# Ordering of the second block's relative-position bias loads on the GpSimd queue against the first block's feed-forward phases and the token turns

A Trainium2 kernel in raw Bass, reviewed for correctness before it was run.

## The reference

~~~python
import jax, jax.numpy as jnp
from jax import lax
import numpy as np
D_MODEL = 2048
BATCH = 1
SEQ = 256
DEPTH = 1
MIX_WIDTH = D_MODEL
MLA_WIDTH = D_MODEL // 2
HGRN_WIDTH = MIX_WIDTH - MLA_WIDTH
MLA_HEADS = 8
MLA_V_DIM = MLA_WIDTH // MLA_HEADS
MLA_NOPE_DIM = 128
MLA_ROPE_DIM = 64
MLA_Q_RANK = D_MODEL // 4
MLA_KV_RANK = D_MODEL // 8
ROPE_BASE = 10000.0
Q_BLOCK = 128
HGRN_HEADS = 8
HGRN_KEY_DIM = 128
HGRN_VAL_DIM = HGRN_WIDTH // HGRN_HEADS
HGRN_QK_WIDTH = HGRN_HEADS * HGRN_KEY_DIM
HGRN_CHUNK = 64
D_FF = 4 * D_MODEL
NORM_EPS = 1e-6
N_MOD = 6
IN_WIDTH = MLA_Q_RANK + MLA_KV_RANK + MLA_ROPE_DIM + 3 * HGRN_QK_WIDTH + 2 * HGRN_WIDTH
def _in_proj_offsets():
    widths = (MLA_Q_RANK, MLA_KV_RANK, MLA_ROPE_DIM, HGRN_QK_WIDTH, HGRN_QK_WIDTH,
              HGRN_QK_WIDTH, HGRN_WIDTH, HGRN_WIDTH)
    return [int(o) for o in np.cumsum(widths)[:-1]]
def _rmsnorm(x, g):
    xf = x.astype(jnp.float32)
    y = xf * lax.rsqrt(jnp.mean(xf * xf, axis=-1, keepdims=True) + NORM_EPS)
    return (y * g.astype(jnp.float32)).astype(x.dtype)
def _rope_angles(positions):
    half = MLA_ROPE_DIM // 2
    inv_freq = ROPE_BASE ** (-jnp.arange(half, dtype=jnp.float32) / half)
    ang = positions.astype(jnp.float32)[..., None] * inv_freq
    return jnp.cos(ang), jnp.sin(ang)
def _apply_rope(x, cos, sin):
    x1, x2 = jnp.split(x.astype(jnp.float32), 2, axis=-1)
    return jnp.concatenate([x1 * cos - x2 * sin, x1 * sin + x2 * cos], axis=-1).astype(x.dtype)
def _mla(q_lat, kv_lat, k_rope, cos, sin, q_norm_g, kv_norm_g, w_uq, w_ukv):
    B, S, _ = q_lat.shape
    H = MLA_HEADS
    q = (_rmsnorm(q_lat, q_norm_g) @ w_uq).reshape(B, S, H, MLA_NOPE_DIM + MLA_ROPE_DIM)
    q_nope = q[..., :MLA_NOPE_DIM]
    q_rope = _apply_rope(q[..., MLA_NOPE_DIM:], cos[:, :, None, :], sin[:, :, None, :])
    kv = (_rmsnorm(kv_lat, kv_norm_g) @ w_ukv).reshape(B, S, H, MLA_NOPE_DIM + MLA_V_DIM)
    k_nope, v = kv[..., :MLA_NOPE_DIM], kv[..., MLA_NOPE_DIM:]
    k_rope = _apply_rope(k_rope, cos, sin)
    scale = (MLA_NOPE_DIM + MLA_ROPE_DIM) ** -0.5
    nb = S // Q_BLOCK
    def to_blocks(t):
        return t.reshape(B, nb, Q_BLOCK, *t.shape[2:]).swapaxes(0, 1)
    def attend(blk):
        qn, qr = blk
        s = (jnp.einsum('bqhd,bkhd->bhqk', qn, k_nope)
             + jnp.einsum('bqhr,bkr->bhqk', qr, k_rope))
        p = jax.nn.softmax(s.astype(jnp.float32) * scale, axis=-1).astype(v.dtype)
        return jnp.einsum('bhqk,bkhd->bqhd', p, v)
    o = lax.map(attend, (to_blocks(q_nope), to_blocks(q_rope)))
    return o.swapaxes(0, 1).reshape(B, S, H * MLA_V_DIM)
def _gla_chunkwise(q, k, v, log_f):
    B, S, H, Dk = q.shape
    Dv = v.shape[-1]
    n = S // HGRN_CHUNK
    def to_chunks(t):
        return t.reshape(B, n, HGRN_CHUNK, H, t.shape[-1]).transpose(1, 0, 3, 2, 4)
    qc, kc, vc = to_chunks(q), to_chunks(k), to_chunks(v)
    bc = jnp.cumsum(to_chunks(log_f), axis=3)
    mask = jnp.tril(jnp.ones((HGRN_CHUNK, HGRN_CHUNK), dtype=bool))[None, None, :, :, None]
    def step(state, inp):
        q_, k_, v_, b_ = inp
        rel = jnp.where(mask, b_[:, :, :, None, :] - b_[:, :, None, :, :], -jnp.inf)
        a = jnp.einsum('bhtd,bhsd,bhtsd->bhts', q_, k_, jnp.exp(rel))
        o = (jnp.einsum('bhts,bhse->bhte', a, v_)
             + jnp.einsum('bhtd,bhde->bhte', q_ * jnp.exp(b_), state))
        b_last = b_[:, :, -1:, :]
        state = (state * jnp.exp(b_last)[:, :, 0, :, None]
                 + jnp.einsum('bhsd,bhse->bhde', k_ * jnp.exp(b_last - b_), v_))
        return state, o
    state0 = jnp.zeros((B, H, Dk, Dv), jnp.float32)
    _, o = lax.scan(step, state0, (qc, kc, vc, bc))
    return o.transpose(1, 0, 3, 2, 4).reshape(B, S, H, Dv)
def _hgrn2_direction(q, f_logit, v, lb):
    f = lb + (1.0 - lb) * jax.nn.sigmoid(f_logit.astype(jnp.float32))
    return _gla_chunkwise(q.astype(jnp.float32), 1.0 - f, v.astype(jnp.float32), jnp.log(f))
def _lower_bound(lb_logits, layer):
    p = jax.nn.softmax(lb_logits.astype(jnp.float32), axis=0)
    return jnp.cumsum(p, axis=0)[layer].reshape(HGRN_HEADS, HGRN_KEY_DIM)
def _hgrn2_bidir(hq, f_fwd, f_bwd, hi, hg, lb_fwd, lb_bwd, norm_g):
    B, S, _ = hq.shape
    q = hq.reshape(B, S, HGRN_HEADS, HGRN_KEY_DIM)
    ff = f_fwd.reshape(B, S, HGRN_HEADS, HGRN_KEY_DIM)
    fb = f_bwd.reshape(B, S, HGRN_HEADS, HGRN_KEY_DIM)
    v = hi.reshape(B, S, HGRN_HEADS, HGRN_VAL_DIM)
    o_fwd = _hgrn2_direction(q, ff, v, lb_fwd)
    o_bwd = jnp.flip(_hgrn2_direction(jnp.flip(q, 1), jnp.flip(fb, 1), jnp.flip(v, 1), lb_bwd), 1)
    o = _rmsnorm(o_fwd + o_bwd, norm_g).reshape(B, S, HGRN_WIDTH)
    return (o * jax.nn.silu(hg.astype(jnp.float32))).astype(hq.dtype)
def first_inputs(seed: int = 0) -> dict:
    key = jax.random.key(seed)
    ks = jax.random.split(key, 24)
    f32 = jnp.float32
    def nrm(k, shape, fan_in, s=1.0):
        return jax.random.normal(k, shape, f32) * (s * fan_in ** -0.5)
    def gain(k, shape):
        return 1.0 + 0.05 * jax.random.normal(k, shape, f32)
    offs = jax.random.randint(ks[2], (BATCH, 1), 0, 1024, dtype=jnp.int32)
    positions = (jnp.arange(SEQ, dtype=jnp.int32)[None, :] + offs).astype(jnp.int32)
    return {
        "x": jax.random.normal(ks[0], (BATCH, SEQ, D_MODEL), f32),
        "c": jax.random.normal(ks[1], (BATCH, D_MODEL), f32),
        "positions": positions,
        "w_mod": nrm(ks[3], (DEPTH, D_MODEL, N_MOD * D_MODEL), D_MODEL, 0.5),
        "b_mod": 0.01 * jax.random.normal(ks[4], (DEPTH, N_MOD * D_MODEL), f32),
        "pre_mix_g": gain(ks[5], (DEPTH, D_MODEL)),
        "post_mix_g": gain(ks[6], (DEPTH, D_MODEL)),
        "pre_mlp_g": gain(ks[7], (DEPTH, D_MODEL)),
        "post_mlp_g": gain(ks[8], (DEPTH, D_MODEL)),
        "w_in": nrm(ks[9], (DEPTH, D_MODEL, IN_WIDTH), D_MODEL),
        "q_norm_g": gain(ks[10], (DEPTH, MLA_Q_RANK)),
        "kv_norm_g": gain(ks[11], (DEPTH, MLA_KV_RANK)),
        "w_uq": nrm(ks[12], (DEPTH, MLA_Q_RANK, MLA_HEADS * (MLA_NOPE_DIM + MLA_ROPE_DIM)), MLA_Q_RANK),
        "w_ukv": nrm(ks[13], (DEPTH, MLA_KV_RANK, MLA_HEADS * (MLA_NOPE_DIM + MLA_V_DIM)), MLA_KV_RANK),
        "hgrn_norm_g": gain(ks[14], (DEPTH, HGRN_VAL_DIM)),
        "hgrn_lb_logits_fwd": 0.1 * jax.random.normal(ks[15], (DEPTH + 1, HGRN_QK_WIDTH), f32),
        "hgrn_lb_logits_bwd": 0.1 * jax.random.normal(ks[16], (DEPTH + 1, HGRN_QK_WIDTH), f32),
        "w_out": nrm(ks[17], (DEPTH, MIX_WIDTH, D_MODEL), MIX_WIDTH),
        "w_up": nrm(ks[18], (DEPTH, D_MODEL, D_FF), D_MODEL),
        "w_down": nrm(ks[19], (DEPTH, D_FF, D_MODEL), D_FF),
    }
def first_block(x, c, positions, w_mod, b_mod, pre_mix_g, post_mix_g, pre_mlp_g, post_mlp_g,
              w_in, q_norm_g, kv_norm_g, w_uq, w_ukv, hgrn_norm_g, hgrn_lb_logits_fwd,
              hgrn_lb_logits_bwd, w_out, w_up, w_down):
    cos, sin = _rope_angles(positions)
    cond = jax.nn.silu(c)
    offsets = _in_proj_offsets()
    for layer in range(DEPTH):
        mod = (cond @ w_mod[layer] + b_mod[layer]).astype(x.dtype)
        shift_a, scale_a, gate_a, shift_m, scale_m, gate_m = [
            m[:, None, :] for m in jnp.split(mod, N_MOD, axis=-1)]
        h = _rmsnorm(x, pre_mix_g[layer]) * (1.0 + scale_a) + shift_a
        proj = h @ w_in[layer]
        q_lat, kv_lat, k_rope, hq, f_fwd, f_bwd, hi, hg = jnp.split(proj, offsets, axis=-1)
        attn_out = _mla(q_lat, kv_lat, k_rope, cos, sin, q_norm_g[layer], kv_norm_g[layer],
                        w_uq[layer], w_ukv[layer])
        rec_out = _hgrn2_bidir(hq, f_fwd, f_bwd, hi, hg,
                               _lower_bound(hgrn_lb_logits_fwd, layer),
                               _lower_bound(hgrn_lb_logits_bwd, layer), hgrn_norm_g[layer])
        mix = jnp.concatenate([attn_out, rec_out], axis=-1) @ w_out[layer]
        x = x + gate_a * _rmsnorm(mix, post_mix_g[layer])
        h = _rmsnorm(x, pre_mlp_g[layer]) * (1.0 + scale_m) + shift_m
        y = jnp.square(jax.nn.relu(h @ w_up[layer])) @ w_down[layer]
        x = x + gate_m * _rmsnorm(y, post_mlp_g[layer])
    return x
GRID_W = 64
WIN_R = 8
WIN_C = 16
ATTN_HEADS = 8
HEAD_DIM = 128
D_ATTN = ATTN_HEADS * HEAD_DIM
D_CONV = D_MODEL // 2
CONV_WIDTH = 31
CONV_PAD = CONV_WIDTH // 2
D_FF_2 = -(-8 * D_MODEL // (3 * 256)) * 256
EPS = 1e-6
IN_SPLITS = [D_ATTN, D_ATTN, D_ATTN, D_CONV, D_CONV, D_MODEL, D_MODEL]
N_IN = sum(IN_SPLITS)
def rms_norm(x, g):
    xf = x.astype(jnp.float32)
    y = xf * lax.rsqrt(jnp.mean(xf * xf, axis=-1, keepdims=True) + EPS) * g.astype(jnp.float32)
    return y.astype(x.dtype)
def layer_norm(x, g, b):
    xf = x.astype(jnp.float32)
    mu = jnp.mean(xf, axis=-1, keepdims=True)
    xc = xf - mu
    var = jnp.mean(xc * xc, axis=-1, keepdims=True)
    y = xc * lax.rsqrt(var + EPS) * g.astype(jnp.float32) + b.astype(jnp.float32)
    return y.astype(x.dtype)
def neighbourhood_attention(q, k, v, rpb):
    B, S, H, Dh = q.shape
    rows = S // GRID_W
    kr = min(WIN_R, rows)
    kc = min(WIN_C, GRID_W)
    qg = q.reshape(B, rows, GRID_W, H, Dh)
    kg = k.reshape(B, rows, GRID_W, H, Dh)
    vg = v.reshape(B, rows, GRID_W, H, Dh)
    col = jnp.arange(GRID_W)
    col_start = jnp.clip(col - kc // 2, 0, GRID_W - kc)
    col_idx = col_start[:, None] + jnp.arange(kc)[None, :]
    dc = col_idx - col[:, None]
    rpb_cols = rpb[:, :, dc + WIN_C - 1]
    scale = HEAD_DIM ** -0.5
    def one_row(r):
        r_start = jnp.clip(r - kr // 2, 0, rows - kr)
        kb = lax.dynamic_slice_in_dim(kg, r_start, kr, axis=1)
        vb = lax.dynamic_slice_in_dim(vg, r_start, kr, axis=1)
        kw = kb[:, :, col_idx]
        vw = vb[:, :, col_idx]
        qr = lax.dynamic_index_in_dim(qg, r, axis=1, keepdims=False)
        s = jnp.einsum('bwhd,biwjhd->bhwij', qr, kw).astype(jnp.float32) * scale
        dr = r_start + jnp.arange(kr) - r
        bias = jnp.transpose(rpb_cols[:, dr + WIN_R - 1], (0, 2, 1, 3))
        s = s + bias[None].astype(jnp.float32)
        p = jax.nn.softmax(s.reshape(B, H, GRID_W, kr * kc), axis=-1)
        p = p.reshape(B, H, GRID_W, kr, kc).astype(vw.dtype)
        return jnp.einsum('bhwij,biwjhd->bwhd', p, vw)
    out = lax.map(one_row, jnp.arange(rows))
    return jnp.transpose(out, (1, 0, 2, 3, 4)).reshape(B, S, H * Dh)
def conformer_conv(a, b, w_dw, b_dw, ln_g, ln_b, w_pw):
    z = a * jax.nn.sigmoid(b)
    z = lax.conv_general_dilated(
        z, w_dw[:, None, :].astype(z.dtype), window_strides=(1,),
        padding=[(CONV_PAD, CONV_PAD)],
        dimension_numbers=('NWC', 'WIO', 'NWC'),
        feature_group_count=z.shape[-1]) + b_dw
    z = layer_norm(z, ln_g, ln_b)
    z = jax.nn.silu(z)
    return z @ w_pw
def second_inputs(seed: int = 0) -> dict:
    key = jax.random.key(seed)
    ks = jax.random.split(key, 20)
    f32 = jnp.float32
    nrm = lambda k, shape, s: jax.random.normal(k, shape, f32) * s
    gain = lambda k, n: 1.0 + 0.05 * jax.random.normal(k, (DEPTH, n), f32)
    return {
        'x': jax.random.normal(ks[0], (BATCH, SEQ, D_MODEL), f32),
        'mix_pre_g': gain(ks[1], D_MODEL),
        'mix_post_g': gain(ks[2], D_MODEL),
        'w_in': nrm(ks[3], (DEPTH, D_MODEL, N_IN), D_MODEL ** -0.5),
        'rpb': nrm(ks[4], (DEPTH, ATTN_HEADS, 2 * WIN_R - 1, 2 * WIN_C - 1), 0.1),
        'w_attn_o': nrm(ks[5], (DEPTH, D_ATTN, D_MODEL), D_ATTN ** -0.5),
        'w_dw': nrm(ks[6], (DEPTH, CONV_WIDTH, D_CONV), CONV_WIDTH ** -0.5),
        'b_dw': nrm(ks[7], (DEPTH, D_CONV), 0.02),
        'conv_ln_g': gain(ks[8], D_CONV),
        'conv_ln_b': nrm(ks[9], (DEPTH, D_CONV), 0.02),
        'w_conv_o': nrm(ks[10], (DEPTH, D_CONV, D_MODEL), D_CONV ** -0.5),
        'w_out': nrm(ks[11], (DEPTH, D_MODEL, D_MODEL), D_MODEL ** -0.5),
        'ffn_pre_g': gain(ks[12], D_MODEL),
        'ffn_post_g': gain(ks[13], D_MODEL),
        'w_gate_up': nrm(ks[14], (DEPTH, D_MODEL, 2 * D_FF_2), D_MODEL ** -0.5),
        'w_down': nrm(ks[15], (DEPTH, D_FF_2, D_MODEL), D_FF_2 ** -0.5),
    }
def second_block(x, mix_pre_g, mix_post_g, w_in, rpb, w_attn_o, w_dw, b_dw,
              conv_ln_g, conv_ln_b, w_conv_o, w_out, ffn_pre_g, ffn_post_g,
              w_gate_up, w_down):
    B, S, D = x.shape
    split_pts = list(np.cumsum(IN_SPLITS)[:-1])
    h = x
    for l in range(DEPTH):
        u = rms_norm(h, mix_pre_g[l])
        proj = u @ w_in[l]
        q, k, v, ca, cb, ga, gb = jnp.split(proj, split_pts, axis=-1)
        q = q.reshape(B, S, ATTN_HEADS, HEAD_DIM)
        k = k.reshape(B, S, ATTN_HEADS, HEAD_DIM)
        v = v.reshape(B, S, ATTN_HEADS, HEAD_DIM)
        y_attn = neighbourhood_attention(q, k, v, rpb[l]) @ w_attn_o[l]
        y_conv = conformer_conv(ca, cb, w_dw[l], b_dw[l], conv_ln_g[l],
                                conv_ln_b[l], w_conv_o[l])
        merged = jax.nn.sigmoid(ga) * y_attn + jax.nn.sigmoid(gb) * y_conv
        h = h + rms_norm(merged @ w_out[l], mix_post_g[l])
        u = rms_norm(h, ffn_pre_g[l])
        gate, up = jnp.split(u @ w_gate_up[l], 2, axis=-1)
        f = (jax.nn.silu(gate) * up) @ w_down[l]
        h = h + rms_norm(f, ffn_post_g[l])
    return h
def setup_inputs(seed=0):
    out = dict(first_inputs(seed))
    for name, value in second_inputs(seed + 1).items():
        if name != "x":
            out[name + "_2"] = value
    return out
def reference(
    x, c, positions, w_mod, b_mod, pre_mix_g, post_mix_g, pre_mlp_g, post_mlp_g, w_in, q_norm_g,
    kv_norm_g, w_uq, w_ukv, hgrn_norm_g, hgrn_lb_logits_fwd, hgrn_lb_logits_bwd, w_out, w_up,
    w_down, mix_pre_g_2, mix_post_g_2, w_in_2, rpb_2, w_attn_o_2, w_dw_2, b_dw_2, conv_ln_g_2,
    conv_ln_b_2, w_conv_o_2, w_out_2, ffn_pre_g_2, ffn_post_g_2, w_gate_up_2, w_down_2,
):
    x = first_block(
        x, c, positions, w_mod, b_mod, pre_mix_g, post_mix_g, pre_mlp_g, post_mlp_g, w_in,
        q_norm_g, kv_norm_g, w_uq, w_ukv, hgrn_norm_g, hgrn_lb_logits_fwd, hgrn_lb_logits_bwd,
        w_out, w_up, w_down,
    )
    return second_block(
        x, mix_pre_g_2, mix_post_g_2, w_in_2, rpb_2, w_attn_o_2, w_dw_2, b_dw_2, conv_ln_g_2,
        conv_ln_b_2, w_conv_o_2, w_out_2, ffn_pre_g_2, ffn_post_g_2, w_gate_up_2, w_down_2,
    )
_drawn_inputs = setup_inputs
def setup_inputs(seed=0):
    import zlib
    import numpy as np
    out = dict(_drawn_inputs(seed))
    spreads = {}
    factors = {'post_mix_g': 2.77,
     'pre_mlp_g': 2.831,
     'post_mlp_g': 2.819,
     'q_norm_g': 8.0,
     'kv_norm_g': 5.683,
     'hgrn_norm_g': 12.739,
     'hgrn_lb_logits_fwd': 3.093,
     'hgrn_lb_logits_bwd': 3.414,
     'rpb_2': 2.677,
     'conv_ln_b_2': 3.74,
     'b_dw_2': 2.782}
    for name, (base, spread) in spreads.items():
        noise = np.random.default_rng([zlib.crc32(name.encode()), seed]).standard_normal(out[name].shape)
        drawn = base * np.exp(spread * noise) if base else spread * noise
        out[name] = __import__('jax').numpy.asarray(drawn.astype(out[name].dtype))
    for name, factor in factors.items():
        out[name] = (out[name] * factor).astype(out[name].dtype)
    return out
~~~

## The kernel before

This version failed with a data race:

~~~text
RaceCondition: Single-core race (core 0)
WRITE(bias_105) without proper synchronization with prior op READ(tmp_up_79) which is DVE instruction #795, but this WRITE is only synchronized with DVE instructions through #785. The current op is SDMA packets on SWDGE queue 0 (qPoolDynamic) engines 0,1,2,3,4,5,6,7,8,9,10,11,12,13,14,15 (#21 on engine 0).
Prior Instruction I-15760 : DVE TensorTensor out=[dt.float32r@ff1_99_set:R[DVE_tmp_15765][[16384, 128], [512, 2], [1, 256]]] in=[dt.float32@tmp_up_79_set+512:[[1024, 128], [1, 512]], dt.float32@ff1_99_set:R[DVE_tmp_15754][[16384, 128], [512, 2], [1, 256]]] op=AluOpType.subtract  update:S[extra]++1
Current Instruction I-1989 :  PL DMACopy wait:S[xh_turned]>=48 out=[dt.float32@bias_105_set:[[4096, 64], [256, 8], [1, 64]]] in=[dt.float32@in_rpb_2_set+169:[[1, 64], [465, 8], [1, 64]]] queue=qPoolDynamic mode=Copy oob_is_err=True cce_op=AluOpType.bypass single_packet=False ant_dge_precooked=False  update:S[bias_landed]+=16
~~~

Parts that the change does not touch are left out, as marked.

~~~python
from contextlib import ExitStack
import numpy as np
import concourse.bass as bass
from concourse import mybir
F32 = mybir.dt.float32
F32R = mybir.dt.float32r
I32 = mybir.dt.int32
U8 = mybir.dt.uint8
ALU = mybir.AluOpType
ACT = mybir.ActivationFunctionType
AX = mybir.AxisListType
P = 128
T = 256
D = 2048
DT = D // P
HEADS = 8
KT = 4
CW = 256
NK = 2
NW = 512
SLOTS = 4
MW = 1024
SECTION_PIECES = 2 * DT
MOD_SLOTS = 4
EPS = 1e-6
Q_RANK, KV_RANK, ROPE = 512, 256, 64
D_FF, D_FF2 = 8192, 5632
N_MOD = 6
MLA_SCALE = 192 ** -0.5
NA_SCALE = 128 ** -0.5
GRID_W, WIN_C, WIN_R, GRID_ROWS = 64, 16, 8, 4
RPB_H, RPB_W = 2 * WIN_R - 1, 2 * WIN_C - 1
TAPS = 31
PAD = TAPS // 2
LEVELS = [1, 2, 4, 8, 16, 32, 64]
N_STEPS = 2 * len(LEVELS)
ROUND_TAPS = 10, 4, 17
TWO_PI = 2 * np.pi
VECTORS = [("c", 16), ("b_mod", 96), ("pre_mix_g", 16), ("post_mix_g", 16), ("pre_mlp_g", 16),
# ... lines 40 to 47 left out
N_COLUMNS = _at
V_TILES = -(-N_COLUMNS // P)
C_IDENT, C_FLIP, C_RT, C_WIN, C_FREQ, C_HEAD = 0, 128, 256, 320, 384, 385
C_COLS = 385 + 2 * HEADS
def constants():
# ... lines 53 to 62 left out
    c[:, C_WIN:C_WIN + GRID_W] = np.where(np.tile(outside, (2, 1)), -1e30, 0.0)
    freq = np.float32(10000.0) ** (-np.arange(half, dtype=np.float32) / np.float32(half))
    c[ROPE:, C_FREQ] = np.tile(freq, 2)
# ... lines 66 to 74 left out
EXTRA = {"plain": 0, "relu2": 3, "add": 1, "gated": 1, "gated_add": 2, "gate": 1, "up": 3, "tokens": 0, "tokens_part": 0,
# ... lines 76 to 121 left out
def build(nc, d, out):
    ctx = ExitStack()
    with ctx:
        at = [-(-nc.sbuf_base // 32) * 32]
        SBUF_END = nc.sbuf_usable_end
# ... lines 127 to 134 left out
        def sem(name):
            return ctx.enter_context(nc.semaphore(name))
# ... lines 137 to 167 left out
        ps = ctx.enter_context(nc.psum_tensor("ps", [P, 8, 512], F32))
# ... lines 169 to 248 left out
        phases = plan([
# ... lines 250 to 257 left out
            Phase("up_1", 8, [(up[1], 0, 2), (up[1], 1, 2)]),
            Phase("down_1", 1, [(down[1], i, 0) for i in range(4)]),
            Phase("in_c", 4, [(in_2, 12, 2), (in_2, 13, 2)]),
            Phase("in_qk", 4, [(in_2, 0, 2), (in_2, 1, 2)]),
# ... lines 262 to 275 left out
        half_ready = sem("half_ready")
        summed = sem("summed")
        mod_products = sem("mod_products")
        mod_landed = [sem(f"mod_landed{s}") for s in range(MOD_SLOTS)]
# ... lines 280 to 310 left out
        def bank_pair(ph, b):
            return (ph.panel0 + b) % 2
        def summed_all(name):
            ph = by_name[name]
            return ph.panel0 + ph.n_panels * ph.iters
        def extra_all(name):
            ph = by_name[name]
            return ph.extra0 + ph.n_extra * ph.iters
        def column(name, i=0, n=1):
            return cols[:, COLUMN[name] + i:COLUMN[name] + i + n]
        class Count:
            def __init__(self, sem_, base=0):
                self.sem, self.base = sem_, base
            def __call__(self, n):
                return self.sem, self.base + n
        UNITS = 2 * HEADS
        ATT_STEPS = UNITS + 3
        shared = {}
        def count(name, steps):
            if name not in shared:
                shared[name] = [sem(name), 0]
            c = Count(*shared[name])
            shared[name][1] += steps
            return c
        class Norm:
            def __init__(self, src, tiles, dim, bank=5):
                self.src, self.tiles, self.dim, self.bank = src, tiles, dim, bank
                self.squared = count("norm_squared", tiles)
                self.added = count("norm_added", tiles)
                self.stat = count("norm_stat", 3)
        class Apply:
            def __init__(self, src, tiles, gain, dst, shift=None):
                self.src, self.tiles, self.gain, self.dst, self.shift = src, tiles, gain, dst, shift
                self.scaled = count("apply_scaled", tiles)
                self.hi = count("apply_hi", tiles)
                self.lo = count("apply_lo", tiles)
        class Residual:
            def __init__(self, src):
                self.src = src
                self.scaled = count("residual_scaled", DT)
                self.added = count("residual_added", 4)
        class Split:
            def __init__(self, src, tiles, dst):
                self.src, self.tiles, self.dst = src, tiles, dst
                self.hi = count("split_hi", tiles // 2)
                self.lo = count("split_lo", tiles // 2)
        class Attention:
            def __init__(self, v, v_tok, prob, prob_t, dst, scale, bias=None, lag=1):
                self.dst = dst
                self.lag = lag
                self.v, self.v_tok, self.prob, self.prob_t = v, v_tok, prob, prob_t
                self.scale, self.bias = scale, bias
                self.v_turned = count("att_v_turned", UNITS)
                self.v_moved = count("att_v_moved", 4)
                self.scores = count("att_scores", UNITS)
                self.biased = count("att_biased", UNITS if bias is not None else 0)
                self.maxed = count("att_maxed", 2 * UNITS)
                self.exped = count("att_exped", UNITS)
                self.inverted = count("att_inverted", UNITS)
                self.normed = count("att_normed", UNITS)
                self.turned = count("att_turned", UNITS)
                self.moved = count("att_moved", UNITS)
                self.out = count("att_out", HEADS)
                self.hi = count("att_hi", HEADS)
                self.lo = count("att_lo", HEADS)
        class Tokens:
            def __init__(self, y, row, gain):
                self.y, self.row, self.gain = y, row, gain
                self.row_mm = count("row_mm", 1)
                self.row_moved = count("row_moved", 4)
                self.squared = count("y_squared", 8)
                self.weighed = count("y_weighed", 4)
                self.stat = count("y_stat", 3)
                self.added = count("x_added", 8)
        class Turn:
            def __init__(self, xh, gain, shift=None, parked=None):
                self.xh, self.gain, self.shift, self.parked = xh, gain, shift, parked
                self.squared = count("x_squared", 8)
                self.stat = count("x_stat", 3)
                self.scaled = count("xh_scaled", 8)
                self.turned = count("xh_turned", DT)
                self.ring = count("h_ring", DT if shift else 0)
                self.hi = count("h_high", DT)
                self.lo = count("h_low", DT)
        t_1 = Turn(xh_0, gains, (mods, 0), x_turned)
        n_q = Norm(proj, 4, Q_RANK, bank=0)
        n_kv = Norm(proj[:, 4:6, :], 2, KV_RANK, bank=1)
        a_q = Apply(proj, 4, column("q_norm_g", 0, 4), lat)
        a_kv = Apply(proj[:, 4:6, :], 2, column("kv_norm_g", 0, 2), lat[:, 4:6])
        att1 = Attention(kv1[:, :, 1, :], v1_tok, prob1, prob1_t, acts, MLA_SCALE, lag=2)
        o_1 = Tokens(y_1, row_1, gate_col)
        t_2 = Turn(y_1, gains, (mods, 3 * DT))
        o_2 = Tokens(y_2, row_2, gate_col)
        t_3 = Turn(y_2, column("mix_pre_g_2", 0, DT))
        att2 = Attention(v2, v2_tok, prob2, prob2_t, heads_2, NA_SCALE, bias, lag=2)
        s_conv = Split(zc, HEADS, acts[:, HEADS:2 * HEADS])
        s_merged = Split(gate2, DT, acts)
        o_3 = Tokens(y_3, row_3, column("mix_post_g_2", 0, DT))
        t_4 = Turn(y_3, column("ffn_pre_g_2", 0, DT))
        o_4 = Tokens(y_4, row_4, column("ffn_post_g_2", 0, DT))
        by_tokens = {"w_o": o_1, "down_0": o_2, "down_1": o_2, "out_2": o_3, "down_2": o_4}
        dve_chain = sem("dve_chain")
        loads = sem("loads")
        const_set, cols_turned, cols_moved, x_parked = map(
            sem, ("const_set", "cols_turned", "cols_moved", "x_parked"))
        x_loads = sem("x_loads")
        late_loads = sem("late_loads")
        c_sig, c_silu = map(sem, ("c_sig", "c_silu"))
        lb_diff, lb_sig, f_sig, f_done, k_done, ksum_done, q_done = map(
            sem, ("lb_diff", "lb_sig", "f_sig", "f_done", "k_done", "ksum_done", "q_done"))
        diag_mm, diag_moved = map(sem, ("diag_mm", "diag_moved"))
        ho_stat, ln_stat = Count(sem("ho_stat")), Count(sem("ln_stat"))
        hv_turned, hv_moved = Count(sem("hv_turned")), Count(sem("hv_moved"))
        level_mm, level_selected, level_updated, off_mm, off_moved = map(
            sem, ("level_mm", "level_selected", "level_updated", "off_mm", "off_moved"))
        ho_mm, ho_moved, ho_sq, ho_sum, hg_sig, hg_gate, h_out, h_hi, h_lo = map(
            sem, ("ho_mm", "ho_moved", "ho_sq", "ho_sum", "hg_sig", "hg_gate", "h_out", "h_hi", "h_lo"))
        pos_landed, angles, sines, rot_mm, rot_done = map(
            sem, ("pos_landed", "angles", "sines", "rot_mm", "rot_done"))
        bias_landed, bias_mm, bias_done, cb_sig, z_done, conv_step = map(
            sem, ("bias_landed", "bias_mm", "bias_done", "cb_sig", "z_done", "conv_step"))
        ln_mm, ln_mean, ln_center, ln_sq, ln_norm, ln_bias, ln_sig, gates_sig = map(
            sem, ("ln_mm", "ln_mean", "ln_center", "ln_sq", "ln_norm", "ln_bias", "ln_sig",
                  "gates_sig"))
        gate_ready, out_stored = map(sem, ("gate_ready", "out_stored"))
        bias_rows = bias[:].rearrange("p s h i c -> p (s h i c)").rearrange("p (n w) -> p n w", w=512)
        block = ctx.enter_context(nc.Block())
        @block.sync
        def _(sp):
            sp.dma_start(consts[:, :], d["consts"]).then_inc(loads, 16)
            for dst, src in vector_loads(d, v_rows, early=True):
                sp.dma_start(dst, src).then_inc(loads, 16)
            def mod_piece(section, pair, s):
                rows = bass.ds(pair * (2 * P) + (s // 2) * P, P)
                col = section * D + (s % 2) * MW
                sp.dma_start(w_mod_slots[:, s, :], w_mod[rows, col:col + MW]).then_inc(landed[s], 16)
            for section in range(2):
                for s in range(SLOTS):
                    if section:
                        sp.wait_ge(mod_products, SECTION_PIECES - SLOTS + s + 1)
                    mod_piece(section, 0, s)
                if section == 0:
                    for half in range(2):
                        sp.dma_start(x_tok[:, half, :], d["x"][0, half * P:(half + 1) * P, :]).then_inc(x_loads, 16)
                with sp.Fori(1, DT // 2) as pair:
                    for s in range(SLOTS):
                        sp.wait_ge(mod_products, pair * SLOTS + (section * SECTION_PIECES - SLOTS + s + 1))
                        mod_piece(section, pair, s)
            def chunk(ph, it, j, first):
                b, k0, kn = ph.chunks[j]
                lin_, p0, stride = ph.body[b]
                free = freed(ph, it, j, first)
                if free is not None:
                    sp.wait_ge(lo_ready, free)
                else:
                    sp.wait_ge(mod_products, 2 * SECTION_PIECES - SLOTS + j + 1)
                row = (lin_.row_tile + k0) * P
                panel = p0 + it * stride
                src = lin_.w[row:row + kn * P, bass.ds(panel * lin_.step + lin_.col0, lin_.width)]
                slot = j % SLOTS
                to = wide[0][:, slot, 0:kn, :] if lin_.by_token else w_raw[:, slot, 0:kn, 0:lin_.width]
                sp.dma_start(to, src.rearrange("(k p) n -> p k n", p=P)).then_inc(landed[slot], 16)
            def side(ph, it, i, first):
                s = ph.side
                n = piece_seq(ph, it, i)
                if not (first and n < MOD_SLOTS):
                    before = s.product0 + (it * s.pieces + (i + 1 - MOD_SLOTS)) * s.rows
                    if first and i < MOD_SLOTS:
                        before = s.product0
                    sp.wait_ge(side_products, before)
                col = s.section * D + i * s.width
                src = w_mod[bass.ds(it * (s.rows * P), s.rows * P), col:col + s.width]
                sp.dma_start(mod_w[:, i % MOD_SLOTS, :].rearrange("p (k n) -> p k n", k=s.rows),
                             src.rearrange("(k p) n -> p k n", p=P)).then_inc(mod_landed[i % MOD_SLOTS], 16)
            for ph in phases:
                if ph.name == "w_o":
                    sp.wait_ge(h_lo, 1)
                for j in range(ph.n_chunks):
                    chunk(ph, 0, j, True)
                    for r, i in pieces_at(ph, j):
                        side(ph, r, i, r == 0)
                if ph.iters > 1:
                    with sp.Fori(1, ph.iters) as it:
                        for j in range(ph.n_chunks):
                            chunk(ph, it, j, False)
                            for _, i in pieces_at(ph, j):
                                side(ph, it, i, False)
            for g in range(8):
                quarter, half = divmod(g, 2)
                cut = slice(quarter * NW, (quarter + 1) * NW)
                sp.wait_ge(*o_4.added(g + 1))
                sp.dma_start(out[0, half * P:(half + 1) * P, cut], y_4[:, half, cut]).then_inc(out_stored, 16)
            sp.wait_ge(out_stored, 8 * 16)
        @block.gpsimd
        def _(pool):
            pool.dma_start(masks_i[:, :], d["masks"]).then_inc(late_loads, 16)
            for dst, src in vector_loads(d, v_rows, early=False):
                pool.dma_start(dst, src).then_inc(late_loads, 16)
            pool.wait_ge(h_lo, 1)
            pool.dma_start(pos_i[ROPE:P, :],
                           d["positions"][0:1, :].to_broadcast([ROPE, T])).then_inc(pos_landed, 16)
            pool.wait_ge(*t_3.turned(DT))
            for r in range(GRID_ROWS):
                for i in range(GRID_ROWS):
                    src = bass.AP(d["rpb_2"].tensor,
                                  (i - r + WIN_R - 1) * RPB_W + WIN_C - 1 - (GRID_W - 1),
                                  [[1, GRID_W], [RPB_H * RPB_W, HEADS], [1, GRID_W]])
                    rows = slice((r % 2) * GRID_W, (r % 2 + 1) * GRID_W)
                    pool.dma_start(bias[rows, r // 2, :, i, :], src).then_inc(bias_landed, 16)
        @block.tensor
        def _(pe):
            def panel(ph, it, b, first):
                lin_ = ph.body[b][0]
                seq, pair = panel_seq(ph, it, b), bank_pair(ph, b)
                if not (first and ph.panel0 + b < 2):
                    pe.wait_ge(summed, seq - 1)
                ids = chunk_ids(ph, b)
                for j in ids:
                    _, k0, kn = ph.chunks[j]
                    slot = j % SLOTS
                    pe.wait_ge(lo_ready, chunk_seq(ph, it, j) + 1)
                    if first and b == 0 and ph.name in ready:
                        pe.wait_ge(*ready[ph.name](k0 + kn))
                    for k in range(kn):
                        kk = k0 + k
                        at_first, at_last = j == ids[0] and k == 0, j == ids[-1] and k == kn - 1
                        for n, c in enumerate(lin_.tiles):
                            hi = w_hi[:, slot, k, c:c + P]
                            lo = w_lo[:, slot, k, c:c + P]
                            bank = 2 * pair + n
                            pe.matmul(ps[:, bank, :], hi, lin_.act[:, kk, :, :], start=at_first,
                                      stop=False, skip_group_check=True)
                            mm = pe.matmul(ps[:, bank, 0:T], lo, lin_.act[:, kk, 0, :], start=False,
                                           stop=at_last, skip_group_check=True)
                    mm.then_inc(chunk_used, 1)
                    beside(ph, j)
            def token_panel(ph, b):
                lin_ = ph.body[b][0]
                seq, pair = panel_seq(ph, 0, b), bank_pair(ph, b)
                pe.wait_ge(summed, seq - 1)
                if b >= 2 and lin_.kind == "tokens":
                    pe.wait_ge(*by_tokens[ph.name].squared(2 * (b - 1)))
                ids = chunk_ids(ph, b)
                for j in ids:
                    _, k0, kn = ph.chunks[j]
                    slot = j % SLOTS
                    pe.wait_ge(lo_ready, chunk_seq(ph, 0, j) + 1)
                    if b == 0 and ph.name in ready:
                        pe.wait_ge(*ready[ph.name](k0 + kn))
                    for k in range(kn):
                        at_first, at_last = j == ids[0] and k == 0, j == ids[-1] and k == kn - 1
                        hi, lo = wide[1][:, slot, k, :], wide[2][:, slot, k, :]
                        for half in range(2):
                            o = ps[:, 2 * pair + half, :]
                            a_hi, a_lo = (lin_.act[:, k0 + k, i, half * P:(half + 1) * P] for i in range(2))
                            pe.matmul(o, a_hi, hi, start=at_first, stop=False)
                            pe.matmul(o, a_hi, lo, start=False, stop=False)
                            mm = pe.matmul(o, a_lo, hi, start=False, stop=at_last)
                    mm.then_inc(chunk_used, 1)
                    beside(ph, j)
            def turn(t, tiles):
                for k in tiles:
                    if k >= 4:
                        pe.wait_ge(*(t.ring if t.shift else t.lo)(k - 3))
                    pe.wait_ge(*t.scaled(2 * (k // 4) + 2))
                    for half in range(2):
                        mm = pe.transpose(ps[:, 4 + k % 4, half * P:(half + 1) * P],
                                          t.xh[:, half, k * P:(k + 1) * P], ident)
                    mm.then_inc(t.turned.sem, 1)
            def spread_row(o):
                for k in range(DT):
                    mm = pe.matmul(ps[:, 4 + k // 4, (k % 4) * P:(k % 4 + 1) * P],
                                   o.gain[:, k:k + 1].to_broadcast([P, P]), ident, start=True, stop=True)
                mm.then_inc(o.row_mm.sem, 1)
            def relu_tiles(name):
                return lambda k: (extra, by_name[name].extra0 + 3 * (k // 2))
            ready = {
                "in_h": t_1.lo, "up_0": t_2.lo, "in_c": t_3.lo, "gate_up": t_4.lo,
                "w_o": lambda k: att1.lo(min(k, HEADS)), "att_o": att2.lo,
                "conv_o": lambda k: s_conv.lo(k // 2), "out_2": lambda k: s_merged.lo(k // 2),
                "down_0": relu_tiles("up_0"), "down_1": relu_tiles("up_1"),
                "down_2": lambda k: (extra, by_name["gate_up"].extra0 + 4 * (k // 2)),
            }
            turns = {"up_0": t_2, "in_c": t_3, "gate_up": t_4}
            def norm(n):
                for k in range(n.tiles):
                    pe.wait_ge(*n.squared(k + 1))
                    pe.matmul(ps[:, n.bank, 0:T], ones[:, :], ring[:, k % 4, :], start=k == 0,
                              stop=k == n.tiles - 1).then_inc(n.added.sem, 1)
            def turn_values(tiles, done):
                for i in range(2 * HEADS):
                    half, h = divmod(i, HEADS)
                    pe.transpose(ps[:, 4 + i // 4, (i % 4) * P:(i % 4 + 1) * P],
                                 tiles[:, h, half * P:(half + 1) * P], ident).then_inc(done.sem, 1)
            def attention_step(a, scores, u):
                def pv(h):
                    pe.wait_ge(*a.moved(2 * h + 2))
                    if h >= 1:
                        pe.wait_ge(*a.lo(h))
                    for s in range(2):
                        mm = pe.matmul(ps[:, 7, 0:T], a.v_tok[:, s, h, :], a.prob_t[:, h % 2, s, :],
                                       start=s == 0, stop=s == 1)
                    mm.then_inc(a.out.sem, 1)
                if u < UNITS:
                    if u >= 2:
                        pe.wait_ge(*a.exped(u - 1))
                    scores(u // 2, u % 2, ps[:, 4 + u % 2, 0:T]).then_inc(a.scores.sem, 1)
                v = u - a.lag
                if 0 <= v < UNITS:
                    pe.wait_ge(*a.normed(v + 1))
                    if v >= 1:
                        pe.wait_ge(*a.moved(v))
                    for s in range(2):
                        mm = pe.transpose(ps[:, 6, s * P:(s + 1) * P],
                                          a.prob[:, v % 2, s * P:(s + 1) * P], ident)
                    mm.then_inc(a.turned.sem, 1)
                h, odd = divmod(u - a.lag - 2, 2)
                if not odd and 0 <= h < HEADS:
                    pv(h)
            def scores_2(h, half, o):
                return pe.matmul(o, q2[:, h, half * P:(half + 1) * P], k2[:, h, :], start=True, stop=True)
            def bias_step(i):
                if i >= 4:
                    pe.wait_ge(bias_done, i - 3)
                pe.matmul(ps[:, 4 + i % 4, :], consts[:, C_FLIP:C_FLIP + P], bias_rows[:, i, :],
                          start=True, stop=True).then_inc(bias_mm, 1)
            def beside(ph, j):
                if ph.name == "in_m" and j % 2 == 1 and j < 2 * N_STEPS - 1:
                    level_step((j + 1) // 2)
                if ph.name == "in_v" and j % 2 == 1 and j < 13:
                    bias_step((j + 3) // 2)
                if ph.name == "in_g" and j % 3 == 2 and (j + 1) // 3 < ATT_STEPS:
                    attention_step(att2, scores_2, (j + 1) // 3)
                if ph.name in turns and j < 2:
                    turn(turns[ph.name], range(4 * j + 8, 4 * j + 12))
                if ph.name == "down_2" and j == 3:
                    spread_row(o_4)
                if ph.name == "att_o" and 1 <= j <= 4:
                    for k in (2 * j - 2, 2 * j - 1):
                        pe.wait_ge(ln_sq, k + 1)
                        pe.matmul(ps[:, 5, 0:T], ones[:, :], ring[:, k % 4, :], start=k == 0,
                                  stop=k == HEADS - 1).then_inc(ln_mm, 1)
            def turn_vectors(tiles):
                for t in tiles:
                    rows = min(P, N_COLUMNS - t * P)
                    pe.transpose(ps[:, 4 + t // 4, (t % 4) * P:(t % 4) * P + rows], v_rows[0:rows, t, :],
                                 consts[0:rows, C_IDENT:C_IDENT + rows]).then_inc(cols_turned, 1)
            def sum_mods(acc, groups, first=0):
                for g in range(first, first + groups):
                    for i in range(8):
                        mm = pe.matmul(ps[:, 4, 8 * g + i:8 * g + i + 1], acc[:, g, i * P:(i + 1) * P],
                                       ones[:, 0:1], start=True, stop=True)
                    mm.then_inc(mod_mm, 1)
            def start():
                pe.wait_ge(loads, 16 * N_EARLY)
                turn_vectors([0])
                pe.wait_ge(cols_moved, 1)
                pe.wait_ge(late_loads, 16 * N_LATE)
                turn_vectors(range(1, V_TILES))
                pe.wait_ge(cols_moved, V_TILES)
                pe.wait_ge(const_set, 2)
                for section in range(2):
                    pe.wait_ge(mod_products, (section + 1) * SECTION_PIECES)
                    sum_mods(mod_acc_a, 2, 2 * section)
                    if section == 0:
                        for g in range(8):
                            half, quarter = divmod(g, 4)
                            if g >= 4:
                                pe.wait_ge(x_parked, g - 3)
                            pe.wait_ge(*t_1.scaled(g + 1))
                            for i in range(4):
                                k = 4 * quarter + i
                                mm = pe.transpose(ps[:, quarter, i * P:(i + 1) * P],
                                                  t_1.xh[:, half, k * P:(k + 1) * P], ident)
                            mm.then_inc(t_1.turned.sem, 2)
            def hgrn_start():
                turn_values(hv, hv_turned)
                pe.wait_ge(*hv_moved(4))
                pe.wait_ge(ksum_done, 1)
                for h in range(HEADS):
                    for half in range(2):
                        i = 2 * h + half
                        cut = slice(half * P, (half + 1) * P)
                        pe.matmul(ps[:, 4 + i // 4, (i % 4) * P:(i % 4 + 1) * P], qb[:, h, cut],
                                  hq[:, h, cut], start=True, stop=True).then_inc(diag_mm, 1)
                pe.wait_ge(diag_moved, 4)
                pe.wait_ge(q_done, 2)
            def level_step(step):
                n, way = divmod(step, 2)
                m = LEVELS[n]
                if n:
                    pe.wait_ge(level_updated, 6 * (n - 1) + 3 * (way + 1))
                kk, qq = ((kf, hq), (kb, qb))[way]
                for i in range(2 * HEADS):
                    h, half = divmod(i, 2)
                    q_ = qq[:, h, half * P:(half + 1) * P].rearrange("p (b two m) -> p b two m", two=2, m=m)
                    o = ps[:, 4 + 2 * way + i // 8, (i % 8) * 64:(i % 8 + 1) * 64]
# ... lines 708 to 741 left out
            def before_in_m():
                pe.wait_ge(summed, summed_all("in_h"))
                pe.wait_ge(side_products, side_all("in_h"))
                sum_mods(mod_acc, 4)
# ... lines 746 to 748 left out
            def before_uq():
                pe.wait_ge(summed, summed_all("in_m"))
                hgrn_end()
                pe.wait_ge(*a_q.lo(4))
                pe.wait_ge(*a_kv.lo(2))
            def before_w_o():
                pe.wait_ge(summed, summed_all("ukv"))
                pe.wait_ge(h_lo, 1)
                for first_, tiles, n in ((0, proj[ROPE:P, 6:7, :], 1), (1, q1, 4)):
# ... lines 758 to 776 left out
            def before_up_0():
                pe.wait_ge(summed, summed_all("w_o"))
                pe.wait_ge(side_products, side_all("w_o"))
                sum_mods(mod_acc, 2)
# ... lines 781 to 793 left out
            def before_in_g():
                pe.wait_ge(summed, summed_all("in_v"))
                pe.wait_ge(bias_done, 8)
                turn_values(att2.v, att2.v_turned)
# ... lines 798 to 829 left out
        def _(act):
# ... lines 831 to 846 left out
            def evict(ph, it, b, first):
# ... lines 848 to 854 left out
                if not (first and ph.panel0 + b < 2):
                    act.wait_ge(summed, seq - 1)
                act.copy(half_sum[:, pair, 0:n, :], ps[:, 2 * pair:2 * pair + n, T:2 * T]).then_inc(half_ready, 1)
                if lin_.kind == "gate":
                    act.wait_ge(summed, seq + 1)
                    if not first:
                        act.wait_ge(extra, extra_seq(ph, it, b))
                    act.activation(gate3[:, :, :], lin_.tmp[:, pair, :, :], ACT.Sigmoid).then_inc(sigmoid_ready, 1)
            def token_squares(ph, b):
# ... lines 864 to 866 left out
                if kind == "tokens_add":
                    act.wait_ge(summed, panel_seq(ph, 0, b) + 1)
                for half in range(2):
                    if b or half:
# ... lines 871 to 1025 left out
            def before_in_m():
                act.wait_ge(summed, summed_all("in_h"))
                hgrn_start()
            def before_uq():
                act.wait_ge(summed, summed_all("in_m"))
                hgrn_end()
            def before_ukv():
# ... lines 1033 to 1050 left out
            def gate_z():
                act.wait_ge(summed, summed_all("in_c"))
                act.activation(cb, cb, ACT.Sigmoid).then_inc(cb_sig, 1)
            def before_in_c():
                boundary(o_2, t_3)
            def before_att_o():
                act.wait_ge(summed, summed_all("in_g"))
                act.activation(gate2[:, 0:DT, :], gate2[:, 0:DT, :], ACT.Sigmoid).then_inc(gates_sig, 1)
            def before_in_g():
# ... lines 1060 to 1079 left out
        def _(dve):
# ... lines 1081 to 1145 left out
            def evict(ph, it, b, first):
# ... lines 1147 to 1157 left out
                if lin_.kind == "plain":
                    dve.tensor_tensor(lin_.out[:, tiles, :], high, low, ALU.add).then_inc(summed, 1)
                    return
                tmp = lin_.tmp[:, pair, :, :]
                dve.tensor_tensor(tmp, high, low, ALU.add).then_inc(summed, 1)
                dve.wait_ge(summed, seq + 1)
                if lin_.kind == "add":
                    o = lin_.out[:, tiles, :]
# ... lines 1166 to 1188 left out
            def token_evict(ph, b):
# ... lines 1190 to 1192 left out
                if kind == "tokens_part":
                    dve.tensor_copy(o.y[:, :, cut], ps[:, bank:bank + 2, :]).then_inc(summed, 1)
                elif kind == "tokens_add":
                    dve.tensor_tensor(o.y[:, :, cut], o.y[:, :, cut], ps[:, bank:bank + 2, :],
                                      ALU.add).then_inc(summed, 1)
                    if b:
                        weigh(o, b - 1)
                else:
# ... lines 1201 to 1205 left out
                    dve.tensor_tensor(o.y[:, 0, cut], ps[:, bank, :], o.row[:, cut],
                                      ALU.mult).then_inc(summed, 1)
            def weigh(o, b):
                cut = slice(b * NW, (b + 1) * NW)
# ... lines 1210 to 1248 left out
            def boundary(o, t, phase):
                inverse_root(y_sums, y_root[:, :], o.stat, o.squared)
                dve.wait_ge(summed, summed_all(phase))
                residual(o, x_tok)
                inverse_root(x_sums, x_root[:, :], t.stat, t.squared)
# ... lines 1254 to 1472 left out
            def before_in_m():
                dve.wait_ge(summed, summed_all("in_h"))
                hgrn_start()
            def before_uq():
                dve.wait_ge(summed, summed_all("in_m"))
                hgrn_end()
            def rope_angles():
# ... lines 1480 to 1498 left out
            def before_w_o():
                r = slice(ROPE, P)
                dve.wait_ge(sines, 1)
                dve.wait_ge(summed, summed_all("ukv"))
                dve.wait_ge(rot_mm, 1)
                kr = proj[r, 6, :]
# ... lines 1505 to 1530 left out
            def before_in_c():
                weigh(o_2, 3)
                dve.wait_ge(*o_2.weighed(4))
                boundary(o_2, t_3, "down_1")
                turn_low(t_3)
            def gate_z():
# ... lines 1537 to 1539 left out
            def before_att_o():
                dve.wait_ge(summed, summed_all("in_g"))
                dve.wait_ge(conv_step, TAPS * HEADS)
                dve.wait_ge(gates_sig, 1)
# ... lines 1544 to 1559 left out
            inverse_root(y_sums, y_root[:, :], o_4.stat, o_4.squared)
            dve.wait_ge(summed, summed_all("down_2"))
            residual(o_4, y_4)
def follow_stream(eng, phases, split, evict, hooks, beside):
# ... lines 1564 to 1599 left out
N_VECTOR_LOADS = sum((COLUMN[n] + r - 1) // P - COLUMN[n] // P + 1 for n, r in VECTORS)
N_EARLY_VECTORS = sum(COLUMN[n] < P for n, _ in VECTORS)
N_EARLY = 1 + N_EARLY_VECTORS
N_LATE = 1 + N_VECTOR_LOADS - N_EARLY_VECTORS
INPUTS = ["x", "positions", "w_mod", "w_in", "w_uq", "w_ukv", "w_out", "w_up", "w_down", "w_in_2",
          "rpb_2", "w_attn_o_2", "w_conv_o_2", "w_out_2", "w_gate_up_2", "w_down_2"]
def kernel(**inputs):
# ... lines 1607 to 1613 left out
    for key, a in arrays.items():
        d[key[3:]] = nc.dram_tensor(key, a.shape, mybir.dt.from_np(a.dtype), kind="ExternalInput").ap()
    out = nc.dram_tensor("out", (1, T, D), F32, kind="ExternalOutput").ap()
# ... lines 1617 to 1620 left out
~~~

## The change

The sixteen DMAs that lay the relative-position bias out in SBUF reuse memory that holds `tmp_up` during the first block's feed-forward. The change makes the GpSimd queue wait until every panel of `down_1` has been summed, in addition to the existing wait on the third turn. Every VectorE read of `tmp_up` comes earlier in VectorE's program than the last `down_1` sum. The bias writes therefore follow all of those reads, and still land before `in_v` uses them.

~~~diff
--- before.py
+++ after.py
@@ -508,8 +508,9 @@
                 pool.dma_start(dst, src).then_inc(late_loads, 16)
             pool.wait_ge(h_lo, 1)
             pool.dma_start(pos_i[ROPE:P, :],
                            d["positions"][0:1, :].to_broadcast([ROPE, T])).then_inc(pos_landed, 16)
+            pool.wait_ge(summed, summed_all("down_1"))
             pool.wait_ge(*t_3.turned(DT))
             for r in range(GRID_ROWS):
                 for i in range(GRID_ROWS):
                     src = bass.AP(d["rpb_2"].tensor,
~~~

## The check

The check is the build for the chip, then a run in the instruction-level simulator with its race detector on. The run must end, and the outputs must be finite and agree with the reference within bounds. The ways it can end:

A. it passes
B. a data race: two accesses to the same memory (SBUF, PSUM or DRAM) that nothing orders, a PSUM bank conflict among them
C. a semaphore race: a wait that different increments can meet, or an increment or clear that is not ordered with a wait and can change what the wait sees
D. deadlock or hang: instructions wait on each other for ever, whether the build finds the cycle, the simulator stops, or the run times out
E. NaN or inf turns up in an output or on the way
F. wrong values: finite, but they differ from the reference by more than the check allows
G. a read of memory that was never written or still holds another tile's data, or an access out of bounds
H. the build refuses the kernel: no space, an operand or instruction that the hardware rules do not allow, or a check of the builder such as low-precision accumulation
I. the chip stops the program with an error

## The review, before the run

**The reported race.** The old wait was `t_3.turned(DT)`. `xh_turned` is shared: `t_1`, `t_2` and `t_3` reserve 16 each, so the threshold is 48, as the message shows. If the 48th increment really came from tile 15 of `t_3`, TensorE would already have waited on `t_3.lo(12)`. VectorE produces that in `turn_low(t_3)`, after `boundary(o_2, t_3, "down_1")`, so all `tmp_up` reads would be covered. The message says otherwise: ordering reaches VectorE #785, and the conflicting read is #795, a register-addressed subtract inside a rolled `up` loop. The threshold must have been met early.

**Count of `xh_turned`.** `panel` ends each chunk with an unconditional `beside(ph, j)`. `beside` runs `if ph.name in turns and j < 2: turn(turns[ph.name], range(4 * j + 8, 4 * j + 12))` and has no test of `first` or `it`. `turns` names `up_0`, `in_c` and `gate_up`. `in_c` has 4 trips; `up_0` is not shown, but `up_1` has 8. Inside a rolled loop each later trip transposes tiles 8..15 again and adds 8.
- `t_1`: 8 groups × 2 = 16.
- `t_2`, first trip of `up_0`: 16, total 32.
- `up_0` trip 1: 40. Trip 2, chunk 1: 48.
- With 8 trips, the total after `up_0` is 32 + 7 × 8 = 88.

This matches the message: TensorE had just waited on `lo_ready` for chunk 1, and VectorE's eviction of the preceding pair-1 panel came a few instructions later. The extra transposes did not block or race in `up_0`. Their `ring` and `scaled` waits were already met, and the first panel waits for all of `t_2.lo`.

**The new wait.** `summed_all("down_1")` is a threshold VectorE already uses in `boundary`, so it is reachable. It covers the `tmp_up` reads. No cycle is visible: `in_v` needs the bias much later. The access patterns, sizes and the 16 DMA increments are unchanged.

**What still depends on the inflated count.** `t_3.turned(DT)` is still met before `t_3` begins, so it orders nothing. The bias loads now start as soon as `down_1` is summed, while `boundary(o_2, t_3, ...)` works. `bias` has 4096 floats per partition and `tmp_up` 1024, so 12 KiB lies over other tensors. The old choice of `t_3.turned(DT)` suggests that some are live until the turn. The layout is not shown.

**PSUM banks 4 to 7 in `t_3` deserve the least trust.** The consumer of `turn` must wait on `t_3.turned(k + 1)`, which is 33 to 48, against a semaphore that already holds about 88. Those waits pass at once. TensorE writes tile 8 into bank 4 only after chunk 0 of `in_c` and `t_3.lo(5)`. The ScalarE high-part pass can go straight from tile 7 to tile 8 and read bank 4 while it still holds tile 4. `lo(5)` orders TensorE only after about the sixth high part, not the ninth, so the write and that read are unordered. The PSUM page of the Trainium skill says that two engines on one bank and quadrant must be kept apart by a semaphore. Stale tiles would also give wrong values, but the detector should stop the run first. `in_c` then adds 3 × 8 more, so `t_4` is worse off.

**Semaphore races.** Only TensorE increments `xh_turned`, in order, so the error is one of count rather than of competing increments.

**Numerics, shapes, space.** These are untouched by one extra wait.

**Chances.** A 5%, B 85%, C 2%, D 2%, E 0.5%, F 3%, G 1%, H 1%, I 0.5%.

Forecast: B

## The result

The version failed with a data race.

~~~text
RaceCondition: Single-core race (core 0)
WRITE(ff1_99) without proper synchronization with prior op READ(y_1_97) which is PE instruction #3681, but this WRITE is only synchronized with PE instructions through #3664.
Prior Instruction I-4428 :  PE Matmult wait:S[xh_scaled]>=14 out=[dt.float32@ps_set+2048:[[4096, 128], [1, 128]]] in=[dt.float32@consts_56_set:[[401, 128], [1, 128]], dt.float32@y_1_97_set+1024:[[4096, 128], [1, 128]]] start_tensor_calc=True stop_tensor_calc=True is_transpose=True tile_size=(128, 128) tile_position=(0, 0) 
Current Instruction I-15757 : DVE TensorScalarPtr out=[dt.float32r@ff1_99_set:R[DVE_tmp_15755][[16384, 128], [512, 2], [1, 256]]] in=[dt.float32@tmp_up_79_set+512:[[1024, 128], [1, 512]], 1] op0=AluOpType.mult reverse0=False op1=AluOpType.bypass reverse1=False apply_transpose=False is_tensor_scalar_addr=False is_scalar_tensor_tensor=False is_tensor_tensor_scan=False negate_second_output=False  update:S[extra]++1
~~~

## The repair

A later version passed the same check. Against the failing version:

~~~diff
--- before.py
+++ after.py
@@ -538,19 +538,19 @@
                         for n, c in enumerate(lin_.tiles):
                             hi = w_hi[:, slot, k, c:c + P]
                             lo = w_lo[:, slot, k, c:c + P]
                             bank = 2 * pair + n
                             pe.matmul(ps[:, bank, :], hi, lin_.act[:, kk, :, :], start=at_first,
                                       stop=False, skip_group_check=True)
                             mm = pe.matmul(ps[:, bank, 0:T], lo, lin_.act[:, kk, 0, :], start=False,
                                            stop=at_last, skip_group_check=True)
                     mm.then_inc(chunk_used, 1)
-                    beside(ph, j)
+                    beside(ph, j, first)
             def token_panel(ph, b):
                 lin_ = ph.body[b][0]
                 seq, pair = panel_seq(ph, 0, b), bank_pair(ph, b)
                 pe.wait_ge(summed, seq - 1)
                 if b >= 2 and lin_.kind == "tokens":
                     pe.wait_ge(*by_tokens[ph.name].squared(2 * (b - 1)))
                 ids = chunk_ids(ph, b)
                 for j in ids:
                     _, k0, kn = ph.chunks[j]
@@ -562,19 +562,19 @@
                         at_first, at_last = j == ids[0] and k == 0, j == ids[-1] and k == kn - 1
                         hi, lo = wide[1][:, slot, k, :], wide[2][:, slot, k, :]
                         for half in range(2):
                             o = ps[:, 2 * pair + half, :]
                             a_hi, a_lo = (lin_.act[:, k0 + k, i, half * P:(half + 1) * P] for i in range(2))
                             pe.matmul(o, a_hi, hi, start=at_first, stop=False)
                             pe.matmul(o, a_hi, lo, start=False, stop=False)
                             mm = pe.matmul(o, a_lo, hi, start=False, stop=at_last)
                     mm.then_inc(chunk_used, 1)
-                    beside(ph, j)
+                    beside(ph, j, True)
             def turn(t, tiles):
                 for k in tiles:
                     if k >= 4:
                         pe.wait_ge(*(t.ring if t.shift else t.lo)(k - 3))
                     pe.wait_ge(*t.scaled(2 * (k // 4) + 2))
                     for half in range(2):
                         mm = pe.transpose(ps[:, 4 + k % 4, half * P:(half + 1) * P],
                                           t.xh[:, half, k * P:(k + 1) * P], ident)
                     mm.then_inc(t.turned.sem, 1)
@@ -629,26 +629,26 @@
                 if not odd and 0 <= h < HEADS:
                     pv(h)
             def scores_2(h, half, o):
                 return pe.matmul(o, q2[:, h, half * P:(half + 1) * P], k2[:, h, :], start=True, stop=True)
             def bias_step(i):
                 if i >= 4:
                     pe.wait_ge(bias_done, i - 3)
                 pe.matmul(ps[:, 4 + i % 4, :], consts[:, C_FLIP:C_FLIP + P], bias_rows[:, i, :],
                           start=True, stop=True).then_inc(bias_mm, 1)
-            def beside(ph, j):
+            def beside(ph, j, first):
                 if ph.name == "in_m" and j % 2 == 1 and j < 2 * N_STEPS - 1:
                     level_step((j + 1) // 2)
                 if ph.name == "in_v" and j % 2 == 1 and j < 13:
                     bias_step((j + 3) // 2)
                 if ph.name == "in_g" and j % 3 == 2 and (j + 1) // 3 < ATT_STEPS:
                     attention_step(att2, scores_2, (j + 1) // 3)
-                if ph.name in turns and j < 2:
+                if ph.name in turns and first and j < 2:
                     turn(turns[ph.name], range(4 * j + 8, 4 * j + 12))
                 if ph.name == "down_2" and j == 3:
                     spread_row(o_4)
                 if ph.name == "att_o" and 1 <= j <= 4:
                     for k in (2 * j - 2, 2 * j - 1):
                         pe.wait_ge(ln_sq, k + 1)
                         pe.matmul(ps[:, 5, 0:T], ones[:, :], ring[:, k % 4, :], start=k == 0,
                                   stop=k == HEADS - 1).then_inc(ln_mm, 1)
             def turn_vectors(tiles):
~~~

## Which parts matter

Each of these was run through the same check:

- the repair without its part at lines 645 to 645 (from `if ph.name in turns and j < 2:`) of the failing version: failed with a data race, as before

## Why

**The fault.** `panel` ends every chunk with `beside(ph, j)`, for every trip of a rolled phase. In `beside`, the line `if ph.name in turns and j < 2:` tests the phase and the chunk but not the trip. The transposes of tiles 8 to 15 are therefore issued again in each later trip, although a turn needs them once.

**Reading the message.**
- The input is `y_1_97_set+1024`. With `t.xh[:, half, k * P:(k + 1) * P]` and 128 columns per tile, that is tile 8, half 0.
- The output `ps_set+2048` is 4 × 512, which is bank 4, as `4 + k % 4` gives.
- The wait is `xh_scaled` at 14. `t_1` takes 8 steps of that shared semaphore, so `t_2.scaled(2 * (8 // 4) + 2)` is 8 + 6 = 14.

The reader is thus the first transpose that `t_2`'s turn issues beside chunk 0 of `up_0`. The writer is a VectorE multiply from `tmp_up` into `ff1` at a register-held address, so it belongs to a rolled trip of an `up` phase. `tmp_up+512` is pair 1.

**The distance.** The write is ordered after TensorE #3664, and the read is #3681. If a chunk holds four k tiles (`KT = 4`) and two column tiles (`CW = 256`), it has 4 × 2 × 2 = 16 matmuls. Then #3664 is the last matmul of one trip, #3665 to #3680 are chunk 0 of the next trip, and #3681 is its first repeated transpose.

The second panel's eviction in one trip waits for that panel's last chunk. TensorE may meanwhile enter the next trip, since panel 0's only wait on `summed` is `pe.wait_ge(summed, seq - 1)`. Nothing orders the repeated read of `y_1` against the eviction's write. The report implies that `y_1` and `ff1` share bytes, so `y_1` should be dead by then.

**What the change did.** The added wait holds back only the bias DMAs. It removed the earlier report by ordering them after all `tmp_up` reads, but left the repeated transposes in place. The earlier report fits the same cause: each repeated trip adds 8 to `xh_turned`, so 48 is reached before `t_3`.

**The repair.** The deciding line is `if ph.name in turns and first and j < 2:`. Without that part, the rest of the repair failed with a data race as before. With it, the reads of `y_1` beside `up_0` occur only in the first trip, ahead of panel 0's last chunk. Every eviction in a rolled trip is ordered after them. `xh_turned` also gains exactly 16 per turn again. This is a cure, not a silencing of the check.

The new `first` parameter and the call `beside(ph, j, first)` only carry the flag. `beside(ph, j, True)` in `token_panel` keeps that call matching the new signature. The pool wait stays in the passing version. By the code it looks redundant for `tmp_up` once the count is right, because the sixteenth step of `t_3` needs `t_3.lo(12)`, which follows VectorE's wait for `down_1`. Removing it is not run.

**Not settled.** The evidence does not fix the exact trip, the chunk layout of `up_0` or the overlay of `y_1` and `ff1`. Whether the expected race on banks 4 to 7 in `t_3` would also have been reported is not run.

## On a chip

The reported pair alone need not corrupt a result: the write into `ff1` keeps its value, and no printed code of `up_0` uses the repeated transpose. The same repeats inflate `xh_turned`, so later turns' waits could pass early on a chip too, giving stale tiles or the bank collision described on the PSUM page of the Trainium skill. This rests on the printed counts; the consumer lines are left out and no chip run is shown.

## The review in hindsight

The review chose the right letter and found the root cause: `beside` has no test of `first` or `it`, so each rolled trip adds 8. The step that decided it was asking how 48 could be reached while VectorE was still in a rolled `up` loop, and then counting 32, 40, 48.

It named the wrong place. It wrote "The extra transposes did not block or race in `up_0`. Their `ring` and `scaled` waits were already met, and the first panel waits for all of `t_2.lo`." That reasoning covers only the semaphore waits and the consumers of the PSUM output. It takes for granted that reading `y_1` again is harmless.

The printed `t_2 = Turn(y_1, ...)` and `t.xh[:, half, k * P:(k + 1) * P]` show that every repeat reads `y_1`. The layout that puts `ff1` over it is left out, so the overlap could not be proved. The suspicion should still have stayed open, especially since the review had already seen `bias` laid over `tmp_up`. The race it forecast in `t_3` would come later in the program, and the checker stopped the run first.

## What to carry to other kernels

When a race report shows a semaphore threshold met too early, count every increment over all trips of every rolled loop before adding another wait: a second wait can remove the report and leave the surplus instructions running. An instruction placed beside a loop body needs a test of the trip if it is meant to run once. For each surplus instruction, check its SBUF inputs as well as its outputs and semaphores, because a repeated read extends the life of a buffer whose bytes may already be reused.
